# A change to a kernel

A Trainium2 kernel in Tile for eight cores. Each change is traced through the code before it is run; then its result is given, and at the end why.

## The inputs

From the reference program:

~~~python
D_MODEL = 1024
BATCH = 1
SEQ = 2048
DEPTH = 1
D_CONV = 512
CONV_K = 3
N_HEADS = 8
HEAD_DIM = 64
D_ATTN = N_HEADS * HEAD_DIM
N_IDX_HEADS = 8
IDX_DIM = 64
TOPK_MAX = 256
Q_BLOCK = 128
N_BUCKETS = 32
MAX_EXACT = 16
MAX_DISTANCE = 128
D_FF = -(-8 * D_MODEL // (3 * 256)) * 256
EPS = 1e-6
PROJ_SIZES = (
    D_CONV, D_CONV, D_CONV,
    D_ATTN, HEAD_DIM, HEAD_DIM,
    N_IDX_HEADS * IDX_DIM, IDX_DIM,
    N_IDX_HEADS,
    D_MODEL, D_MODEL,
)
N_PROJ = int(sum(PROJ_SIZES))
PROJ_SPLITS = [int(v) for v in np.cumsum(PROJ_SIZES)[:-1]]
kernel_name = "hybrid_shortconv_dsa_gated_block"
_drawn_inputs = setup_float32
def setup_float32(seed: int = 0) -> dict:
    key = jax.random.key(0)
    ks = jax.random.split(key, 16)
    f32 = jnp.float32
    nrm = lambda k, shape, scale: jax.random.normal(k, shape, f32) * scale
    return {
        "x": nrm(ks[0], (BATCH, SEQ, D_MODEL), 1.0),
        "g_mix": 1.0 + nrm(ks[1], (DEPTH, D_MODEL), 0.02),
        "w_in": nrm(ks[2], (DEPTH, D_MODEL, N_PROJ), D_MODEL ** -0.5),
        "b_gate": nrm(ks[3], (DEPTH, 2 * D_MODEL), 0.02),
        "conv_w": nrm(ks[4], (DEPTH, CONV_K, D_CONV), CONV_K ** -0.5),
        "w_branch_a": nrm(ks[5], (DEPTH, D_CONV, D_MODEL), D_CONV ** -0.5),
        "w_branch_b": nrm(ks[6], (DEPTH, D_ATTN, D_MODEL), D_ATTN ** -0.5),
        "w_out": nrm(ks[7], (DEPTH, D_MODEL, D_MODEL), D_MODEL ** -0.5),
        "rel_bias": nrm(ks[8], (N_BUCKETS, N_HEADS), 0.5),
        "g_ffn": 1.0 + nrm(ks[9], (DEPTH, D_MODEL), 0.02),
        "w_ffn_gate": nrm(ks[10], (DEPTH, D_MODEL, D_FF), D_MODEL ** -0.5),
        "w_ffn_up": nrm(ks[11], (DEPTH, D_MODEL, D_FF), D_MODEL ** -0.5),
        "w_ffn_down": nrm(ks[12], (DEPTH, D_FF, D_MODEL), D_FF ** -0.5),
        "g_final": 1.0 + nrm(ks[13], (D_MODEL,), 0.02),
    }
def setup_float32(seed=0):
    import zlib
    import numpy as np
    out = dict(_drawn_inputs(seed))
    spreads = {}
    factors = {'b_gate': 8.0, 'rel_bias': 3.096, 'g_ffn': 4.255, 'g_final': 2.743}
    for name, (base, spread) in spreads.items():
        noise = np.random.default_rng([zlib.crc32(name.encode()), seed]).standard_normal(out[name].shape)
        drawn = base * np.exp(spread * noise) if base else spread * noise
        out[name] = __import__('jax').numpy.asarray(drawn.astype(out[name].dtype))
    for name, factor in factors.items():
        out[name] = (out[name] * factor).astype(out[name].dtype)
    return out
def setup_inputs():
    return {k: jnp.asarray(v).astype(jnp.bfloat16) for k, v in setup_float32(0).items()}
~~~

## The kernel

This version passes the check below. Lines that stand in the diff are not repeated here, as marked.

~~~python
import math
import numpy as np
import ml_dtypes
import concourse.bass as bass
from concourse import mybir
BF = mybir.dt.bfloat16
F32 = mybir.dt.float32
F16 = mybir.dt.float16
ALU = mybir.AluOpType
AF = mybir.ActivationFunctionType
AX = mybir.AxisListType
S, D, H, DFF, TOPK = 2048, 1024, 8, 2816, 256
NFB = DFF // 128
EPS = 1e-6
BIG = 1e30
N_ITER = 10
GROUPS = [list(range(8))]
def input_shard_spec():
    return {}
def _bucket(n):
    n = np.maximum(n, 0)
    with np.errstate(divide="ignore"):
        large = 16 + (
            np.log(np.maximum(n, 1).astype(np.float32) / np.float32(16))
            / np.float32(math.log(8.0))
            * np.float32(16)
        ).astype(np.int32)
    return np.where(n < 16, n, np.minimum(large, 31))
def _tables():
    u = np.arange(-124, 260)
    oh = np.zeros((4, 32, u.size), np.float32)
    for i in range(4):
        bk = _bucket(i + 128 - u)
        oh[i] = bk[None, :] == np.arange(32)[:, None]
    oh = oh.reshape(128, u.size).astype(ml_dtypes.bfloat16)
    t = np.arange(S)
    n = (t + 1).astype(np.float64)
    big = n > TOPK
    k = np.where(big, TOPK, 1)
    tok = np.zeros((S, 8), np.float32)
    ncols = np.where(t < 1024, 1024.0, 2048.0)
    tok[:, 0] = ncols / n
    tok[:, 1] = np.sqrt((k - 1) / (n - k + 1)) * 1.001 + 1e-3
    tok[:, 2] = np.sqrt((n - k) / k) * 1.001 + 1e-3
    tok[:, 3] = np.where(big, 3e38, -1e20)
    tok[:, 4] = np.where(big, 1e-30, 1e6)
    tok[:, 5] = (t >= 2).astype(np.float32)
    pad = np.zeros((1, 15 * 128), np.float32)
    pad[:, : 7 * 128] = -BIG
    tri = np.where(np.arange(128)[None, :] > np.arange(128)[:, None], -BIG, 0.0)
    return oh, tok, pad.astype(ml_dtypes.bfloat16), tri.astype(ml_dtypes.bfloat16)
def kernel(tc, ins, outs):
    nc = tc.nc
    V, A, G, PE, SP = nc.vector, nc.scalar, nc.gpsimd, nc.tensor, nc.sync
    out = outs[0]
    x = ins["x"][0]
    w_in = ins["w_in"][0].rearrange("(c p) n -> p c n", p=128)
    wa_d = ins["w_branch_a"][0].rearrange("(c p) n -> p c n", p=128)
    wb_d = ins["w_branch_b"][0].rearrange("(c p) n -> p c n", p=128)
    wo_d = ins["w_out"][0].rearrange("(c p) n -> p c n", p=128)
    wg_d = ins["w_ffn_gate"][0].rearrange("(c p) n -> p c n", p=128)
    wu_d = ins["w_ffn_up"][0].rearrange("(c p) n -> p c n", p=128)
    wd_d = ins["w_ffn_down"][0].rearrange("(c p) n -> p c n", p=128)
    oh_np, tok_np, pad_np, tri_np = _tables()
    oh_d = nc.inline_tensor(oh_np, name="oh_tab")
    tok_d = nc.inline_tensor(tok_np, name="tok_tab")
    pad_d = nc.inline_tensor(pad_np, name="pad_tab")
    tri_d = nc.inline_tensor(tri_np, name="tri_tab")
    id_d = nc.inline_tensor(np.eye(128, dtype=np.float32).astype(ml_dtypes.bfloat16), name="id_tab")
    pid = nc.partition_id()
    from contextlib import ExitStack
    with ExitStack() as st:
        const = st.enter_context(tc.sbuf_pool(name="const", bufs=1))
        wp = st.enter_context(tc.sbuf_pool(name="wp", bufs=7))
        big = st.enter_context(tc.psum_pool(name="big", bufs=2))
        acc = st.enter_context(tc.psum_pool(name="acc", bufs=4))
        dram = st.enter_context(tc.tile_pool(name="dram", bufs=1, space=bass.MemoryType.DRAM))
        def cst(shape, dt, name):
            return const.tile(shape, dt, name=name)
        def pacc(shape=(128, 512), dt=F32):
# ... lines 81 to 144 stand in the diff
            rms(xs[s][:], gmix, hs[s][:], 128, f"m{s}")
            tp = pacc([128, 8, 128], BF)
            for c in range(8):
                PE.transpose(tp[:, c, :], hs[s][:, 128 * c : 128 * c + 128], ident[:])
            A.copy(hTv[:, :, s, 2:130], tp[:])
        rms(xh[:], gmix, hh[:], 4, "mh")
        tp = pacc([128, 8, 4], BF)
        for c in range(8):
            PE.transpose(tp[:, c, :], hh[:, 128 * c : 128 * c + 128], ident[0:4, 0:4])
        V.tensor_copy(hTv[:, :, :, 0:2], tp[:].rearrange("p c (s t) -> p c s t", s=2))
        def mm_cols(ps, wt, lo, n, halo=False):
            for c in range(8):
                PE.matmul(ps, wt[:, c, lo : lo + n], hT[:, c, :] if halo else hTv[:, c, :, 2:130], start=c == 0, stop=c == 7)
        mine = at([64, 3, 256], BF, "mine")
        every = at([64, 8, 3, 256], BF, "every", tag="T0")
        for i, lo in ((1, 640), (0, 0), (2, 64)):
            ps = pacc([64, 256])
            mm_cols(ps[:], w_kvi, lo, 64)
            (A.copy if i == 1 else V.tensor_copy)(mine[:, i, :], ps[:])
        cc_cm = tc.collective(replica_groups=GROUPS, shared_outs=[every[:]], sems=1)
        cc = cc_cm.__enter__()
        inc = cc.remote_dma_broadcast_einops(
            every[:].rearrange("p r i t -> p r (i t)"), mine[:].rearrange("p i t -> p (i t)"),
            remote_sem=cc.sems[0], repeat="R p f -> S p R f")
# ... lines 169 to 175 stand in the diff
            V.tensor_copy(iqT[:, b, :], ps[:])
        diag = at([128, 2, 8, 128], BF, "diag")
        iwt = at([128, 2, 8], F32, "iwt")
        for s in range(2):
            ps = pacc([128, 8])
            for c in range(8):
                PE.matmul(ps[:], hTv[:, c, s, 2:130], w_kvi[:, c, 704:712], start=c == 0, stop=c == 7)
# ... lines 183 to 287 stand in the diff
                    else:
                        V.tensor_scalar(r[:].rearrange("p a b -> p (a b)"), d[:], 0.0, None, ALU.max)
                    if g == ng - 1:
                        G.affine_select(r[:, :, 384:512], r[:, :, 384:512], pattern=[[0, 2], [-1, 128]], compare_op=ALU.is_ge, fill=0.0, base=0, channel_multiplier=1)
                    rts.append(r)
                for hp in range(4):
# ... lines 294 to 303 stand in the diff
            V.tensor_scalar(e2[:], e2[:], tk[:, 0:1], None, ALU.mult)
            V.tensor_tensor(sd[:], mu[:], mu[:], ALU.mult)
            V.tensor_tensor(e2[:], e2[:], sd[:], ALU.subtract)
            V.tensor_scalar(e2[:], e2[:], 0.0, None, ALU.max)
            G.tensor_tensor(sd[:], e2[:], phalf[:], ALU.pow)
            V.tensor_scalar(lo[:], sd[:], tk[:, 1:2], -1.0, ALU.mult, ALU.mult)
            V.tensor_tensor(lo[:], lo[:], mu[:], ALU.add)
            V.tensor_scalar(wd[:], tk[:, 1:2], tk[:, 2:3], None, ALU.add)
# ... lines 312 to 329 stand in the diff
                    V.tensor_scalar(dd[:], cnts[:, i : i + 1], float(TOPK), 0.5, ALU.is_ge, ALU.subtract)
                    V.scalar_tensor_tensor(y[:], dd[:], 2.0 ** -(i + 1), y[:], ALU.mult, ALU.add)
# ... lines 332 to 337 stand in the diff
                    A.activation(j8[:], s32[:], AF.Sign, bias=y[:], accum_out=cnts[:, i : i + 1])
                    V.tensor_scalar(dd[:], cnts[:, i : i + 1], float(2 * TOPK - W), 0.5, ALU.is_ge, ALU.subtract)
                    V.scalar_tensor_tensor(y[:], dd[:], -(2.0 ** -(i + 1)), y[:], ALU.mult, ALU.add)
                V.tensor_scalar(hi_[:], y[:], -1.0, 2.0 ** -(N_ITER + 1), ALU.mult, ALU.add)
                V.tensor_scalar(cnts[:], cnts[:], 0.5, float(W // 2), ALU.mult, ALU.add)
                cmp_src = s32
            c2 = small(f"c2{s}", N_ITER)
            chi = small(f"chi{s}")
            V.scalar_tensor_tensor(c2[:], cnts[:], float(TOPK), cnts[:], ALU.is_lt, ALU.mult)
            V.tensor_reduce(chi[:], c2[:], AX.X, ALU.max)
            V.tensor_scalar(chi[:], chi[:], -1.0, float(TOPK - 1), ALU.mult, ALU.add)
            V.tensor_scalar(chi[:], chi[:], 7.0, None, ALU.min)
            vm = at([128, W], F32, f"vm{s}", tag=("T5", "T0")[s])
            v8 = small(f"v8{s}", 8)
            V.scalar_tensor_tensor(vm[:], cmp_src[:], hi_[:], s32[:], ALU.is_lt, ALU.mult)
            V.max(v8[:], vm[:])
            V.scalar_tensor_tensor(v8[:], iota8[:], chi[:], v8[:], ALU.is_ge, ALU.mult)
            thr = small(f"thr{s}")
            V.tensor_reduce(thr[:], v8[:], AX.X, ALU.max)
            V.tensor_tensor(thr[:], thr[:], tk[:, 3:4], ALU.min)
            sel = at([128, W], BF, f"sel{s}", tag=("T7", "TL0")[s])
            V.tensor_scalar(sel[:], s32[:], thr[:], None, ALU.is_ge)
            mT = at([128, W // 128, 128], BF, f"mT{s}", tag=("T8", "T4")[s])
            for q in range(W // 1024):
# ... lines 362 to 386 stand in the diff
            o = [pacc([128, 4, 65]) for _ in range(2)]
            for c in range(nch):
                near = nch - 1 - c
                L = pbig()
                for par in range(2):
                    Lp = L[:, 512 * par : 512 * par + 512]
# ... lines 393 to 399 stand in the diff
                A.activation(p[:].rearrange("p h t -> p (h t)"), L[:], AF.Exp)
                V.tensor_tensor(pm[:], p[:], selT[s][:, c, None, :].broadcast_to([128, 8, 128]), ALU.mult)
                for par in range(2):
# ... lines 403 to 409 stand in the diff
            ps = pacc([128, 4, 128], BF)
# ... lines 411 to 442 stand in the diff
            wg = wload(wg_d[:, :, 512 * q : 512 * q + n], 8, n)
            wu = wload(wu_d[:, :, 512 * q : 512 * q + n], 8, n)
            for b in range(0, n // 128, 2):
                pg, pu = pacc([128, 2, 256]), pacc([128, 2, 256])
                for w, p in ((wg, pg), (wu, pu)):
                    for e in range(2):
                        for c in range(8):
                            PE.matmul(p[:, e, :], w[:, c, 128 * (b + e) : 128 * (b + e) + 128], h2T[:, c].rearrange("p s t -> p (s t)"), start=c == 0, stop=c == 7)
                f = 4 * q + b
                sg = ffp.tile([128, 2, 256], F32, name="sg", tag="sg", bufs=2)
# ... lines 453 to 459 stand in the diff
                for f in range(NFB):
                    PE.matmul(ps[:, 512 * n : 512 * n + 512], ff[:, f, 128 * s : 128 * s + 128], wds[f // 4][:, f % 4, 512 * n : 512 * n + 512], start=f == 0, stop=f == NFB - 1)
            x2 = ffp.tile([128, D], F32, name=f"x2{s}")
            o = ffp.tile([128, D], BF, name=f"o{s}")
# ... lines 464 to 469 stand in the diff
~~~

## The check

Each version is built for the chip and then run in the instruction-level simulator with its race detector on. The run must end, and the outputs must be finite and agree with the reference within bounds. A version can fail by a data race, a semaphore race, a deadlock, NaN or inf, wrong values, a read of memory that it has not written, or a refusal by the build. The simulator fills memory that was never written with NaN and refuses most reads of bytes that still belong to an earlier tile. Tile gives a tile its slot at its first write; tiles of one tag take their slots in the order in which the code first writes them, while other ready work may be reordered; a deadlock over slots is found when the kernel is built.

## Change 1, to the kernel above

~~~diff
--- before.py
+++ after.py
@@ -81,64 +81,68 @@
             return acc.tile(list(shape), dt, name="acc", tag="acc")
         def pbig():
             return big.tile([128, 1024], F32, name="big", tag="big")
-        xs = [cst([128, D], BF, f"x{s}") for s in range(2)]
-        xh = cst([4, D], BF, "xh")
-        ident = cst([128, 128], BF, "ident")
-        gmix = cst([128, D], BF, "gmix")
-        gffn = cst([128, D], BF, "gffn")
-        gfin = cst([128, D], BF, "gfin")
-        tok = [cst([128, 8], F32, f"tok{s}") for s in range(2)]
-        for s in range(2):
-            SP.dma_start(out=xs[s][:], in_=x[bass.ds(pid * 128 + 1024 * s, 128), :])
-        A.dma_start(out=xh[0:2, :], in_=x[bass.ds((pid * 128 + 2046) % 2048, 2), :])
-        A.dma_start(out=xh[2:4, :], in_=x[bass.ds(pid * 128 + 1022, 2), :])
-        A.dma_start(out=gmix[:], in_=ins["g_mix"][0].partition_broadcast(128))
-        A.dma_start(out=ident[:], in_=id_d[:, :])
-        for s in range(2):
-            A.dma_start(out=tok[s][:], in_=tok_d[bass.ds(pid * 128 + 1024 * s, 128), :])
+        att_cm = tc.sbuf_pool(name="att", bufs=1)
+        att = att_cm.__enter__()
+        def at(shape, dt, name, **kw):
+            return att.tile(shape, dt, name=name, **kw)
         def wload(src, c, n):
             t = wp.tile([128, c, n], BF, name="w", tag="w")
             SP.dma_start(out=t[:], in_=src)
             return t
-        att_cm = tc.sbuf_pool(name="att", bufs=1)
-        att = att_cm.__enter__()
-        def at(shape, dt, name, **kw):
-            return att.tile(shape, dt, name=name, **kw)
+        xs = [cst([128, D], BF, f"x{s}") for s in range(2)]
+        xh = at([4, D], BF, "xh", tag="T7")
+        ident = cst([128, 128], BF, "ident")
+        gmix = const.tile([128, D], BF, name="gmix", tag="gmix")
+        gffn = cst([128, D], BF, "gffn")
+        tok = [cst([128, 8], F32, f"tok{s}") for s in range(2)]
+        padrow = at([1, 1024], BF, "padrow", tag="T5")
+        ones1 = cst([1, 128], BF, "ones1")
+        tri = cst([128, 128], BF, "tri")
+        ohs = at([128, oh_np.shape[1]], BF, "ohs")
+        rel4 = cst([128, 8], BF, "rel4")
+        r31 = cst([128, 8], BF, "r31")
+        prow = cst([28, 128], BF, "prow")
+        mhalf = cst([128, 1], F32, "mhalf")
+        phalf = cst([128, 1], F32, "phalf")
+        iota8 = cst([128, 8], F32, "iota8")
+        hflag = cst([128, 1], F32, "hflag")
         w_kvi = at([128, 8, 712], BF, "w_kvi", tag="T6")
+        V.memset(mhalf[:], -0.5)
+        V.memset(phalf[:], 0.5)
+        V.memset(ones1[:], 1.0)
+        for s in range(2):
+            SP.dma_start(out=xs[s][:], in_=x[bass.ds(pid * 128 + 1024 * s, 128), :])
+        A.dma_start(out=gmix[:], in_=ins["g_mix"][0].partition_broadcast(128))
+        A.dma_start(out=ident[:], in_=id_d[:, :])
         SP.dma_start(out=w_kvi[:], in_=w_in[:, :, 2048:2760])
         w_q = wload(w_in[:, :, 1536:2048], 8, 512)
-        padrow = cst([1, 1024], BF, "padrow")
-        ones1 = cst([1, 128], BF, "ones1")
-        tri = cst([128, 128], BF, "tri")
+        w_cc = wload(w_in[:, :, 512:1024], 8, 512)
+        w_cx = wload(w_in[:, :, 1024:1536], 8, 512)
+        w_cb = wload(w_in[:, :, 0:512], 8, 512)
+        G.dma_start(out=xh[0:2, :], in_=x[bass.ds((pid * 128 + 2046) % 2048, 2), :])
+        G.dma_start(out=xh[2:4, :], in_=x[bass.ds(pid * 128 + 1022, 2), :])
+        for s in (1, 0):
+            G.dma_start(out=tok[s][:], in_=tok_d[bass.ds(pid * 128 + 1024 * s, 128), :])
         G.dma_start(out=padrow[:], in_=pad_d[:, bass.ds(pid * 128, 1024)])
         G.dma_start(out=tri[:], in_=tri_d[:, :])
-        V.memset(ones1[:], 1.0)
-        ohs = at([128, oh_np.shape[1]], BF, "ohs")
         G.dma_start(out=ohs[:], in_=oh_d[:, :])
-        rel4 = cst([128, 8], BF, "rel4")
         for i in range(4):
             G.dma_start(out=rel4[32 * i : 32 * i + 32, :], in_=ins["rel_bias"][:, :])
-        r31 = cst([128, 8], BF, "r31")
         G.dma_start(out=r31[:], in_=ins["rel_bias"][31, :].partition_broadcast(128))
-        prow = cst([28, 128], BF, "prow")
         G.dma_start(out=prow[0:12, :], in_=ins["conv_w"][0].rearrange("k (c p) -> (k c) p", p=128))
         G.dma_start(out=prow[12:28, :], in_=ins["b_gate"][0].rearrange("(c p) -> c p", p=128))
+        G.dma_start(out=hflag[:], in_=tok_d[bass.ds(pid * 128, 1), 5].partition_broadcast(128))
         G.dma_start(out=gffn[:], in_=ins["g_ffn"][0].partition_broadcast(128))
-        G.dma_start(out=gfin[:], in_=ins["g_final"][:].partition_broadcast(128))
-        mhalf = cst([128, 1], F32, "mhalf")
-        V.memset(mhalf[:], -0.5)
-        iota8 = cst([128, 8], F32, "iota8")
         G.iota(iota8[:], pattern=[[1, 8]], base=0, channel_multiplier=0, allow_small_or_imprecise_dtypes=True)
-        junk = cst([128, D], BF, "junk")
         def rms(src, gb, dst, p, tag):
             ss = cst([128, 1], F32, f"ss{tag}")
             rs = cst([128, 1], F32, f"rs{tag}")
-            A.activation(junk[:p, :], src, AF.Square, accum_out=ss[:p, :])
+            A.activation(dst, src, AF.Square, accum_out=ss[:p, :])
             V.tensor_scalar(ss[:p, :], ss[:p, :], 1.0 / D, EPS, ALU.mult, ALU.add)
             G.tensor_tensor(rs[:p, :], ss[:p, :], mhalf[:p, :], ALU.pow)
             V.scalar_tensor_tensor(dst, src, rs[:p, :], gb[:p, :], ALU.mult, ALU.mult)
         hs = [cst([128, D], BF, f"h{s}") for s in range(2)]
-        hh = cst([4, D], BF, "hh")
+        hh = at([4, D], BF, "hh", tag="T8")
         hT = cst([128, 8, 260], BF, "hT")
         hTv = hT[:].rearrange("p c (s t) -> p c s t", s=2)
         for s in range(2):
@@ -169,7 +173,6 @@
         cc.wait_inc(cc.sems[0], 16, acquire=[every[:]])
         cc_cm.__exit__(None, None, None)
         iqT = at([128, 4, 256], BF, "iqT")
-        qT = at([128, 4, 256], BF, "qT")
         for b in range(4):
             ps = pacc([128, 256])
             mm_cols(ps[:], w_kvi, 128 + 128 * b, 128)
@@ -183,105 +186,40 @@
             V.tensor_copy(iwt[:, s, :], ps[:])
             for h in range(8):
                 V.tensor_scalar(diag[:, s, h, :], ident[:], iwt[:, s, h : h + 1], None, ALU.mult)
-        for b in range(4):
-            ps = pacc([128, 256])
-            mm_cols(ps[:], w_q, 128 * b, 128)
-            A.mul(qT[:, b, :], ps[:], 0.125)
-        rdiff = cst([128, 8], F32, "rdiff")
-        rhi = cst([128, 8], BF, "rhi")
-        rlo = cst([128, 8], BF, "rlo")
-        V.tensor_tensor(rdiff[:], rel4[:], r31[:], ALU.subtract)
-        V.tensor_copy(rhi[:], rdiff[:])
-        V.tensor_tensor(rlo[:], rdiff[:], rhi[:], ALU.subtract)
-        bd = cst([128, 2, 4, 8], BF, "bd")
-        V.memset(bd[:], 0.0)
-        for i in range(4):
-            V.tensor_copy(bd[32 * i : 32 * i + 32, 0, i, :], rhi[32 * i : 32 * i + 32, :])
-            V.tensor_copy(bd[32 * i : 32 * i + 32, 1, i, :], rlo[32 * i : 32 * i + 32, :])
-        biasT = at([128, 2, 2, 2, 4, 128], BF, "biasT")
-        for j in range(2):
-            for q in range(4):
-                ps = pacc([128, 8, 2, 4, 8])
-                for g in range(8):
-                    tg = 8 * q + g
-                    o = 124 + 128 * (1 - j) - 4 * tg
-                    PE.matmul(ps[:, g], ohs[:, o : o + 128], bd[:].rearrange("p a i h -> p (a i h)"), start=g == 0, stop=g == 7, skip_group_check=True)
-                for hl in range(2):
-                    for par in range(2):
-                        o_ap = biasT[:, hl, j, par, :, 32 * q : 32 * q + 32].rearrange("p h (g i) -> p g i h", i=4)
-                        V.tensor_copy(o_ap, ps[:, :, hl, :, par::2])
-        pT = cst([128, 28], F32, "pT")
-        ps = pacc([128, 28], BF)
-        PE.transpose(ps[:], prow[:], ident[0:28, 0:28])
-        V.tensor_copy(pT[:], ps[:])
-        w_cc = wload(w_in[:, :, 512:1024], 8, 512)
-        w_cx = wload(w_in[:, :, 1024:1536], 8, 512)
-        w_cb = wload(w_in[:, :, 0:512], 8, 512)
-        yaT = cst([128, 4, 256], BF, "yaT")
-        for b in range(4):
-            px, pc, pb = pacc([128, 260]), pacc([128, 260]), pacc([128, 2, 128])
-            mm_cols(px[:], w_cx, 128 * b, 128, halo=True)
-            mm_cols(pc[:], w_cc, 128 * b, 128, halo=True)
-            mm_cols(pb[:], w_cb, 128 * b, 128)
-            cx = const.tile([128, 260], F32, name="cx", tag="cx", bufs=2)
-            u = const.tile([128, 2, 130], F32, name="u", tag="u", bufs=2)
-            y = const.tile([128, 2, 128], F32, name="y", tag="y", bufs=2)
-            A.copy(cx[:], px[:])
-            V.tensor_tensor(u[:].rearrange("p s t -> p (s t)"), pc[:], cx[:], ALU.mult)
-            if b == 0:
-                hflag = cst([128, 1], F32, "hflag")
-                G.dma_start(out=hflag[:], in_=tok_d[bass.ds(pid * 128, 1), 5].partition_broadcast(128))
-            V.tensor_scalar(u[:, 0, 0:2], u[:, 0, 0:2], hflag[:], None, ALU.mult)
-            V.tensor_scalar(y[:], u[:, :, 0:128], pT[:, b : b + 1], None, ALU.mult)
-            V.scalar_tensor_tensor(y[:], u[:, :, 1:129], pT[:, 4 + b : 5 + b], y[:], ALU.mult, ALU.add)
-            V.scalar_tensor_tensor(y[:], u[:, :, 2:130], pT[:, 8 + b : 9 + b], y[:], ALU.mult, ALU.add)
-            V.tensor_tensor(yaT[:, b, :].rearrange("p (s t) -> p s t", s=2), pb[:], y[:], ALU.mult)
         NB = 23
-        lin = [at([128, NB * 128], BF, f"lin{i}", tag=f"TL{i}") for i in range(2)]
-        lv = at([64, NB * 128], BF, "lv", tag="T3")
-        win = [at([128, 2048], BF, f"win{i}") for i in range(2)]
-        wv = at([64, 2048], BF, "wv", tag="T4")
         vpid = nc.vector.partition_id()
         ev = every[:].rearrange("p r i (s t) -> p i s r t", s=2)
-        for i in (1, 0):
-            G.memset(lin[i][:, 0 : 7 * 128], 0.0)
+        wins = {}
+        def window(i):
+            li = at([128, NB * 128], BF, f"lin{i}", tag=f"TL{i}")
+            w = at([128, 2048], BF, f"win{i}")
+            G.memset(li[:, 0 : 7 * 128], 0.0)
             for half in range(2):
                 for s in range(2):
-                    o = lin[i][64 * half : 64 * half + 64, (7 + 8 * s) * 128 : (15 + 8 * s) * 128].rearrange("p (r t) -> p r t", t=128)
-                    (V.tensor_copy if half == 0 else A.copy)(o, ev[:, i, s])
-            V.tensor_copy(win[i][:], lin[i][:, bass.ds(vpid * 128, 2048)])
-        G.memset(lv[:, 0 : 7 * 128], 0.0)
-        for s in range(2):
-            o = lv[:, (7 + 8 * s) * 128 : (15 + 8 * s) * 128].rearrange("p (r t) -> p r t", t=128)
-            A.copy(o, ev[:, 2, s])
-        V.tensor_copy(wv[:], lv[:, bass.ds(vpid * 128, 2048)])
-        vw = at([128, 16, 65], BF, "vw")
-        V.memset(vw[:, :, 64:65], 1.0)
-        for q in range(2):
-            ps = pacc([128, 8, 64], BF)
-            for g in range(8):
-                c = 8 * q + g
-                PE.transpose(ps[:, g, :], wv[:, 128 * c : 128 * c + 128], ident[0:64, 0:64])
-            A.copy(vw[:, 8 * q : 8 * q + 8, 0:64], ps[:])
+                    o = li[64 * half : 64 * half + 64, (7 + 8 * s) * 128 : (15 + 8 * s) * 128].rearrange("p (r t) -> p r t", t=128)
+                    (A.copy if half == 1 and s == 1 else V.tensor_copy)(o, ev[:, i, s])
+            V.tensor_copy(w[:], li[:, bass.ds(vpid * 128, 2048)])
+            wins[i] = w
+        window(1)
         selT = [None, None]
         def small(name, n=1):
             return at([128, n], F32, name)
-        def index(s):
+        raws, stats = {}, {}
+        def scores(s):
             W = 1024 * (s + 1)
             ng = W // 512
-            tk = tok[s]
+            raw = at([128, W], F32, f"raw{s}", tag=("T3", "T6")[s])
+            raws[s] = raw
             st6 = at([128, ng, 6], F32, f"st6{s}")
             mv = small(f"mv{s}", 2)
-            scs = []
             for g in range(ng):
                 sc = pacc()
-                scs.append(sc)
                 rts = []
                 for hp in range(4):
                     d = pbig()
                     for par in range(2):
                         PE.matmul(d[:, 512 * par : 512 * par + 512], iqT[64 * par : 64 * par + 64, hp, 128 * s : 128 * s + 128],
-                                  win[1][64 * par : 64 * par + 64, 512 * g : 512 * g + 512], start=True, stop=True)
+                                  wins[1][64 * par : 64 * par + 64, 512 * g : 512 * g + 512], start=True, stop=True)
                     r = att.tile([128, 2, 512], BF, name="r", tag="r", bufs=6)
                     if hp % 2 == 0:
                         A.activation(r[:].rearrange("p a b -> p (a b)"), d[:], AF.Relu)
@@ -294,10 +232,16 @@
                     for par in range(2):
                         PE.matmul(sc[:], diag[:, s, 2 * hp + par, :], rts[hp][:, par, :], start=hp == 0 and par == 0, stop=hp == 3 and par == 1, skip_group_check=True)
                 V.bn_stats(st6[:, g, :], sc[:])
+                if g < 2:
+                    PE.matmul(sc[:], ones1[:], padrow[:, 512 * g : 512 * g + 512], start=False, stop=True, skip_group_check=True)
+                if g == ng - 1:
+                    PE.matmul(sc[:, 384:512], ident[:], tri[:], start=False, stop=True, skip_group_check=True)
+                A.copy(raw[:, 512 * g : 512 * g + 512], sc[:])
             V.bn_aggr(mv[:], st6[:].rearrange("p g s -> p (g s)"))
-            for g in range(min(2, ng)):
-                PE.matmul(scs[g][:], ones1[:], padrow[:, 512 * g : 512 * g + 512], start=False, stop=True, skip_group_check=True)
-            PE.matmul(scs[ng - 1][:, 384:512], ident[:], tri[:], start=False, stop=True, skip_group_check=True)
+            stats[s] = mv
+        def topk(s):
+            W = 1024 * (s + 1)
+            tk, mv, raw = tok[s], stats[s], raws[s]
             mu, e2, sd, lo, hi, wd, sa, sb = (small(f"{n}{s}") for n in ("mu", "e2", "sd", "lo", "hi", "wd", "sa", "sb"))
             V.tensor_scalar(mu[:], mv[:, 0:1], tk[:, 0:1], None, ALU.mult)
             V.scalar_tensor_tensor(e2[:], mv[:, 0:1], mv[:, 0:1], mv[:, 1:2], ALU.mult, ALU.add)
@@ -312,18 +256,16 @@
             V.tensor_scalar(wd[:], wd[:], sd[:], tk[:, 4:5], ALU.mult, ALU.add)
             V.reciprocal(sa[:], wd[:])
             V.tensor_scalar(sb[:], lo[:], sa[:], -1.0, ALU.mult, ALU.mult)
-            s32 = at([128, W], F32, f"s32_{s}", tag=("T3", "T6")[s])
-            for g in range(ng):
-                A.activation(s32[:, 512 * g : 512 * g + 512], scs[g][:], AF.Identity, bias=sb[:], scale=sa[:])
             y = small(f"y{s}")
             cnts = small(f"cn{s}", N_ITER)
             dd = small(f"dd{s}")
             hi_ = small(f"hy{s}")
             if s == 1:
                 s16 = at([128, W], F16, "s16", tag="TL1")
-                for g in range(ng):
-                    V.tensor_scalar(s16[:, 512 * g : 512 * g + 512], s32[:, 512 * g : 512 * g + 512], -8.0, None, ALU.max)
                 j16 = at([128, W], F16, "j16", tag="T0")
+                A.activation(s16[:], raw[:], AF.Relu, bias=sb[:], scale=sa[:])
+                s32 = raw
+                A.activation(s32[:], raw[:], AF.Relu, bias=sb[:], scale=sa[:])
                 V.memset(y[:], 0.5)
                 for i in range(N_ITER):
                     V.tensor_scalar(j16[:], s16[:], y[:], 0.0, ALU.is_ge, ALU.add, accum_out=cnts[:, i : i + 1])
@@ -332,6 +274,8 @@
                 V.tensor_scalar(hi_[:], y[:], 2.0 ** -(N_ITER + 1), None, ALU.add)
                 cmp_src = s16
             else:
+                s32 = raw
+                A.activation(s32[:], raw[:], AF.Identity, bias=sb[:], scale=sa[:])
                 j8 = at([128, W], BF, "j8", tag="T5")
                 V.memset(y[:], -0.5)
                 for i in range(N_ITER):
@@ -362,25 +306,60 @@
                 ps = pacc([128, 8, 128], BF)
                 for g in range(8):
                     PE.transpose(ps[:, g, :], sel[:, 1024 * q + 128 * g : 1024 * q + 128 * g + 128], ident[:])
-                A.copy(mT[:, 8 * q : 8 * q + 8, :], ps[:])
+                (A.copy if q == 0 else V.tensor_copy)(mT[:, 8 * q : 8 * q + 8, :], ps[:])
             selT[s] = mT
-        phalf = cst([128, 1], F32, "phalf")
-        V.memset(phalf[:], 0.5)
-        index(1)
-        index(0)
-        w_a = wload(wa_d, 4, 1024)
-        w_g = [wload(w_in[:, :, 2760 + 512 * i : 3272 + 512 * i], 8, 512) for i in range(4)]
-        gate = cst([128, 16, 256], BF, "gate")
-        for b in range(16):
+        scores(1)
+        scores(0)
+        topk(1)
+        topk(0)
+        qT = at([128, 4, 256], BF, "qT")
+        for b in range(4):
             ps = pacc([128, 256])
-            mm_cols(ps[:], w_g[b // 4], 128 * (b % 4), 128)
-            A.activation(gate[:, b, :], ps[:], AF.Sigmoid, bias=pT[:, 12 + b : 13 + b])
-        mg = cst([128, 8, 256], BF, "mg")
-        for b in range(8):
-            ps = pacc([128, 256])
-            for c in range(4):
-                PE.matmul(ps[:], w_a[:, c, 128 * b : 128 * b + 128], yaT[:, c, :], start=c == 0, stop=c == 3)
-            V.tensor_tensor(gate[:, b, :], gate[:, b, :], ps[:], ALU.mult)
+            mm_cols(ps[:], w_q, 128 * b, 128)
+            A.mul(qT[:, b, :], ps[:], 0.125)
+        window(0)
+        lv = at([64, NB * 128], BF, "lv", tag="T3")
+        wv = at([64, 2048], BF, "wv", tag="T4")
+        G.memset(lv[:, 0 : 7 * 128], 0.0)
+        for s in range(2):
+            o = lv[:, (7 + 8 * s) * 128 : (15 + 8 * s) * 128].rearrange("p (r t) -> p r t", t=128)
+            A.copy(o, ev[:, 2, s])
+        V.tensor_copy(wv[:], lv[:, bass.ds(vpid * 128, 2048)])
+        vw = at([128, 16, 65], BF, "vw")
+        V.memset(vw[:, :, 64:65], 1.0)
+        for q in range(2):
+            ps = pacc([128, 8, 64], BF)
+            for g in range(8):
+                c = 8 * q + g
+                PE.transpose(ps[:, g, :], wv[:, 128 * c : 128 * c + 128], ident[0:64, 0:64])
+            A.copy(vw[:, 8 * q : 8 * q + 8, 0:64], ps[:])
+        rdiff = cst([128, 8], F32, "rdiff")
+        rhi = cst([128, 8], BF, "rhi")
+        rlo = cst([128, 8], BF, "rlo")
+        V.tensor_tensor(rdiff[:], rel4[:], r31[:], ALU.subtract)
+        V.tensor_copy(rhi[:], rdiff[:])
+        V.tensor_tensor(rlo[:], rdiff[:], rhi[:], ALU.subtract)
+        bd = cst([128, 2, 4, 8], BF, "bd")
+        V.memset(bd[:], 0.0)
+        for i in range(4):
+            V.tensor_copy(bd[32 * i : 32 * i + 32, 0, i, :], rhi[32 * i : 32 * i + 32, :])
+            V.tensor_copy(bd[32 * i : 32 * i + 32, 1, i, :], rlo[32 * i : 32 * i + 32, :])
+        biasT = at([128, 2, 2, 2, 4, 128], BF, "biasT")
+        for j in range(2):
+            for q in range(4):
+                ps = pacc([128, 8, 2, 4, 8])
+                for g in range(8):
+                    tg = 8 * q + g
+                    o = 124 + 128 * (1 - j) - 4 * tg
+                    PE.matmul(ps[:, g], ohs[:, o : o + 128], bd[:].rearrange("p a i h -> p (a i h)"), start=g == 0, stop=g == 7, skip_group_check=True)
+                for hl in range(2):
+                    for par in range(2):
+                        o_ap = biasT[:, hl, j, par, :, 32 * q : 32 * q + 32].rearrange("p h (g i) -> p g i h", i=4)
+                        V.tensor_copy(o_ap, ps[:, :, hl, :, par::2])
+        pT = cst([128, 28], F32, "pT")
+        ps = pacc([128, 28], BF)
+        PE.transpose(ps[:], prow[:], ident[0:28, 0:28])
+        V.tensor_copy(pT[:], ps[:])
         attnT = cst([128, 4, 256], BF, "attnT")
         def attend(s):
             nch = 8 * (s + 1)
@@ -393,7 +372,7 @@
                     if near < 2:
                         for hl in range(2):
                             PE.matmul(Lp, ident[:], biasT[:, hl, near, par].rearrange("p h t -> p (h t)"), start=hl == 0, stop=False, skip_group_check=True)
-                    PE.matmul(Lp, win[0][64 * par : 64 * par + 64, 128 * c : 128 * c + 128],
+                    PE.matmul(Lp, wins[0][64 * par : 64 * par + 64, 128 * c : 128 * c + 128],
                               qT[64 * par : 64 * par + 64, :, 128 * s : 128 * s + 128], start=near >= 2, stop=True, skip_group_check=True)
                 p = att.tile([128, 8, 128], BF, name="p", tag="r", bufs=6)
                 pm = att.tile([128, 8, 128], BF, name="pm", tag="r", bufs=6)
@@ -403,7 +382,7 @@
                     for hp in range(4):
                         PE.matmul(o[par][:, hp, :], pm[:, 4 * par + hp, :], vw[:, c, :], start=c == 0 and hp == 0, stop=c == nch - 1, skip_group_check=True)
             rec = at([128, 2, 4], F32, f"rec{s}")
-            on = at([128, 4, 2, 64], BF, f"on{s}")
+            on = at([128, 4, 2, 64], BF, f"on{s}", tag="r", bufs=6)
             for par in range(2):
                 V.reciprocal(rec[:, par, :], o[par][:, :, 64])
                 V.tensor_tensor(on[:, :, par, :], o[par][:, :, 0:64], rec[:, par, :, None].broadcast_to([128, 4, 64]), ALU.mult)
@@ -411,32 +390,71 @@
             for hp in range(4):
                 PE.transpose(ps[:, hp, :], on[:, hp].rearrange("p a d -> p (a d)"), ident[:])
             V.tensor_copy(attnT[:, :, 128 * s : 128 * s + 128], ps[:])
-        attend(0)
-        attend(1)
-        att_cm.__exit__(None, None, None)
-        ffp = st.enter_context(tc.sbuf_pool(name="ffp", bufs=1))
-        w_b = wload(wb_d, 4, 1024)
-        w_o = [wload(wo_d[:, :, 512 * i : 512 * i + 512], 8, 512) for i in range(2)]
+        yaT = cst([128, 4, 256], BF, "yaT")
+        for b in range(4):
+            px, pc, pb = pacc([128, 260]), pacc([128, 260]), pacc([128, 2, 128])
+            mm_cols(px[:], w_cx, 128 * b, 128, halo=True)
+            mm_cols(pc[:], w_cc, 128 * b, 128, halo=True)
+            mm_cols(pb[:], w_cb, 128 * b, 128)
+            cx = const.tile([128, 260], F32, name="cx", tag="cx", bufs=2)
+            u = const.tile([128, 2, 130], F32, name="u", tag="u", bufs=2)
+            y = const.tile([128, 2, 128], F32, name="y", tag="y", bufs=2)
+            A.copy(cx[:], px[:])
+            V.tensor_tensor(u[:].rearrange("p s t -> p (s t)"), pc[:], cx[:], ALU.mult)
+            V.tensor_scalar(u[:, 0, 0:2], u[:, 0, 0:2], hflag[:], None, ALU.mult)
+            V.tensor_scalar(y[:], u[:, :, 0:128], pT[:, b : b + 1], None, ALU.mult)
+            V.scalar_tensor_tensor(y[:], u[:, :, 1:129], pT[:, 4 + b : 5 + b], y[:], ALU.mult, ALU.add)
+            V.scalar_tensor_tensor(y[:], u[:, :, 2:130], pT[:, 8 + b : 9 + b], y[:], ALU.mult, ALU.add)
+            V.tensor_tensor(yaT[:, b, :].rearrange("p (s t) -> p s t", s=2), pb[:], y[:], ALU.mult)
+        w_a = wload(wa_d, 4, 1024)
+        w_g = [wload(w_in[:, :, 2760 + 512 * i : 3272 + 512 * i], 8, 512) for i in range(4)]
+        pTh = cst([128, 16], F32, "pTh")
+        V.tensor_scalar(pTh[:], pT[:, 12:28], 0.5, None, ALU.mult)
+        gate = cst([128, 16, 256], BF, "gate")
+        for b in range(16):
+            ps = pacc([128, 256])
+            mm_cols(ps[:], w_g[b // 4], 128 * (b % 4), 128)
+            A.activation(gate[:, b, :], ps[:], AF.Tanh, bias=pTh[:, b : b + 1], scale=0.5)
+            if b % 4 == 3:
+                V.tensor_scalar(gate[:, b - 3 : b + 1, :], gate[:, b - 3 : b + 1, :], 0.5, 0.5, ALU.mult, ALU.add)
+        mg = cst([128, 8, 256], BF, "mg")
         for b in range(8):
             ps = pacc([128, 256])
             for c in range(4):
-                PE.matmul(ps[:], w_b[:, c, 128 * b : 128 * b + 128], attnT[:, c, :], start=c == 0, stop=c == 3)
-            t = const.tile([128, 256], F32, name="mt", tag="mt", bufs=2)
-            V.tensor_tensor(t[:], gate[:, 8 + b, :], ps[:], ALU.mult)
-            V.tensor_tensor(mg[:, b, :], t[:], gate[:, b, :], ALU.add)
-        x1 = [ffp.tile([128, D], F32, name=f"x1{s}") for s in range(2)]
-        h2T = ffp.tile([128, 8, 2, 128], BF, name="h2T")
-        for s in range(2):
-            ps = pbig()
+                PE.matmul(ps[:], w_a[:, c, 128 * b : 128 * b + 128], yaT[:, c, :], start=c == 0, stop=c == 3)
+            V.tensor_tensor(gate[:, b, :], gate[:, b, :], ps[:], ALU.mult)
+        w_b = wload(wb_d, 4, 1024)
+        w_o = [wload(wo_d[:, :, 512 * i : 512 * i + 512], 8, 512) for i in range(2)]
+        x1 = [cst([128, D], F32, f"x1{s}") for s in range(2)]
+        h2T = cst([128, 8, 2, 128], BF, "h2T")
+        def post(s):
+            sl = slice(128 * s, 128 * s + 128)
+            for b in range(0, 8, 4):
+                ps = pacc([128, 4, 128])
+                for e in range(4):
+                    for c in range(4):
+                        PE.matmul(ps[:, e, :], w_b[:, c, 128 * (b + e) : 128 * (b + e) + 128], attnT[:, c, sl], start=c == 0, stop=c == 3)
+                t = const.tile([128, 4, 128], F32, name="mt", tag="mt", bufs=1)
+                V.tensor_tensor(t[:], gate[:, 8 + b : 12 + b, sl], ps[:], ALU.mult)
+                V.tensor_tensor(mg[:, b : b + 4, sl], t[:], gate[:, b : b + 4, sl], ALU.add)
             for n in range(2):
+                ps = pacc()
                 for c in range(8):
-                    PE.matmul(ps[:, 512 * n : 512 * n + 512], mg[:, c, 128 * s : 128 * s + 128], w_o[n][:, c, :], start=c == 0, stop=c == 7)
-            V.tensor_tensor(x1[s][:], ps[:], xs[s][:], ALU.add)
+                    PE.matmul(ps[:], mg[:, c, sl], w_o[n][:, c, :], start=c == 0, stop=c == 7)
+                V.tensor_tensor(x1[s][:, 512 * n : 512 * n + 512], ps[:], xs[s][:, 512 * n : 512 * n + 512], ALU.add)
             rms(x1[s][:], gffn, hs[s][:], 128, f"f{s}")
             tp = pacc([128, 8, 128], BF)
             for c in range(8):
                 PE.transpose(tp[:, c, :], hs[s][:, 128 * c : 128 * c + 128], ident[:])
             A.copy(h2T[:, :, s, :], tp[:])
+        attend(0)
+        attend(1)
+        post(0)
+        post(1)
+        att_cm.__exit__(None, None, None)
+        gfin = const.tile([128, D], BF, name="gfin", tag="gmix")
+        G.dma_start(out=gfin[:], in_=ins["g_final"][:].partition_broadcast(128))
+        ffp = st.enter_context(tc.sbuf_pool(name="ffp", bufs=1))
         ff = ffp.tile([128, NFB, 256], BF, name="ff")
         for q in range(6):
             n = min(512, DFF - 512 * q)
@@ -453,7 +471,7 @@
                 A.activation(sg[:], pg[:], AF.Silu)
                 V.tensor_tensor(ff[:, f : f + 2, :], sg[:], pu[:], ALU.mult)
         wds = [wload(wd_d[:, 4 * q : min(4 * q + 4, NFB), :], min(4, NFB - 4 * q), 1024) for q in range(6)]
-        fin = [dram.tile([8, 128, D], BF, name=f"fin{s}") for s in range(2)]
+        fin = [ffp.tile([128, 8, D], BF, name=f"fin{s}") for s in range(2)]
         for s in range(2):
             ps = pbig()
             for n in range(2):
@@ -464,6 +482,6 @@
             V.tensor_tensor(x2[:], ps[:], x1[s][:], ALU.add)
             rms(x2[:], gfin, o[:], 128, f"o{s}")
             with tc.collective(replica_groups=GROUPS, shared_outs=[fin[s][:]], sems=1) as c2:
-                c2.remote_dma_broadcast_einops(fin[s][:], o[:], remote_sem=c2.sems[0], repeat="R p f -> S R p f")
+                c2.remote_dma_broadcast_einops(fin[s][:], o[:], remote_sem=c2.sems[0], repeat="R p f -> S p R f")
                 c2.wait_inc(c2.sems[0], 16, acquire=[fin[s][:]])
-            SP.dma_start(out=out[0, 1024 * s : 1024 * s + 1024, :], in_=fin[s][:].rearrange("r p f -> (r p) f"))
+            SP.dma_start(out=out[0, 1024 * s : 1024 * s + 1024, :].rearrange("(r p) f -> p r f", p=128), in_=fin[s][:])
~~~

### Trace

1. The hunks, in order.
 - Setup: the pool `att` opens earlier. `xh` moves to tag T7, `hh` to T8, `padrow` to T5. `gfin` leaves setup and later shares tag `gmix`. `junk` goes, and `rms` squares into `dst`. Loads are reordered, and `w_cc`, `w_cx`, `w_cb` load early. `phalf` and `hflag` move up.
 - After the collective: `qT` is no longer declared there.
 - Middle: the q projection, bias, conv, lin0 and v window blocks are cut. `window(i)` takes tag TL0 or TL1, and only `window(1)` runs early. `index` splits into `scores` (raw0 in T3, raw1 in T6) and `topk`. Pad and tri matmuls move inside the g loop.
 - topk: `s32 = raw` is rescaled in place. `s16` is produced by Relu.
 - After topk: `qT`, `window(0)`, `lv` (T3), `wv` (T4), `vw`, bias and `pT` follow.
 - attend: `wins[0]`; `on` moves to tag r.
 - Tail: conv, gates by Tanh, `post(s)`, `gfin`; `fin` becomes an SBUF tile.

2. Setup. Does `rms` writing `dst` twice break anything? Square writes `dst` on ScalarE, and `scalar_tensor_tensor` then overwrites it from `src`. It is a tracked WAW on the same tile, and `src` differs from `dst` in each printed call. It closes. `hh` in T8 and `xh` in T7 are last read by the halo rms and transposes, before `mT0` and `sel0` take those tags. `padrow` in T5 is last read by the padding matmuls of `scores(0)`, before `j8`.

3. Space, in bytes per partition.
 - const: xs 4096, gmix and gffn 4096, hs 4096, hT 4160, yaT 2048, cx/u/y 6208, gate 8192, mg 4096, attnT 2048, x1 8192, h2T 4096, mt 2048, and about 2000 of small tiles; about 55400.
 - wp: 7 × 8192 = 57344.
 - att: T0 12288, TL0 and TL1 11776, the two win tiles 8192, T3 5888, T6 11392, T4 4096, T5 4096, T7 and T8 4096, r 12288, mine 1536, iqT and qT 4096, diag 4096, biasT 8192, vw 2080, ohs 768, and about 1440 of small tiles; about 96300.
 - The total is about 209,000. The Trainium skill's SBUF page leaves about 208 KiB usable, 212,992 bytes. It fits narrowly, and `ffp` (about 60 KB) opens only after `att` has closed.

4. Scores. `bn_stats` reads `sc` before the pad matmul, then pad and tri matmuls accumulate, then `A.copy` writes raw. For s=0, g=1 takes both the pad and the tri matmul; for s=1, g=0 and 1 take the pad and g=3 the tri. The group's `start` matmul covers all 512 columns of the bank, so under the PSUM page's rule the later `start=False` writes add. Each `sc` now lives one trip, which is lighter on the four acc slots. Four `r` tiles per trip fit the six slots. It closes.

5. topk values. For s=1 every token has n > 256, and `lo` is the lower bound on the threshold, so Relu only flattens scores below the searched interval to 0. Masked -1e30 also becomes 0. Then `vm`, `thr` and `sel` compare within (0, 1]. For s=0 Identity is kept, so tokens with few keys keep their -1e20 threshold route. No value fault appears there.

6. Tag lists, from the order of first writes in code: `window(1)`, `scores(1)`, `scores(0)`, `topk(1)`, `topk(0)`, `qT`, `window(0)`, `lv`, `wv`.
 - T0: every, j16, vm1 (`tag=("T5", "T0")[s]` with s=1).
 - T3: raw0, lv.
 - T4: mT1 (`("T8", "T4")[s]`), wv.
 - T5: padrow, j8, vm0.
 - T6: w_kvi, raw1.
 - T7: xh, sel0.
 - T8: hh, mT0.
 - TL0: sel1 (`("T7", "TL0")[s]`), lin0.
 - TL1: lin1, s16.
 The pool has `bufs=1`, so each of these tags has one slot. A later tile of a tag waits for the release of the earlier one, and the release depends on all its accessors.

7. T6: the last readers of `w_kvi` are the `iqT` and `iwt` matmuls. Those feed `scores` and need nothing of raw1. It closes. TL1: lin1 is last read by the copy into `win1`, before s16. It closes. T3: raw0 must be released before `lv`; its last readers are in `topk(0)`, which uses T5, T7 and T8 only, so that edge alone makes no cycle.

8. T0: who still reads `every` when `j16` is first written? `ev` is a view of `every`. `window(0)` reads it through `ev[:, 0, s]`, and `A.copy(o, ev[:, 2, s])` reads it for `lv`. Both come after `topk(1)`. So the first write of `j16`, in `V.tensor_scalar(j16[:], s16[:], ...)`, waits for those readers. Can `window(0)` run ahead of `topk(1)`? It needs `lin0` in TL0, whose first write `G.memset(li[:, 0 : 7 * 128], 0.0)` comes after sel1 in tag order. sel1 is written from `thr`, which comes from vm1 and `cnts`, and `cnts` is the accumulator output of the j16 instructions. The chain closes on itself: j16 waits for the release of every, that waits for the `window(0)` copies, those wait for lin0, lin0 for the release of sel1, sel1 for j16. This is a cycle with no free edge.

9. T4: is there a second one? `wv` is first written after mT1. `selT[1]` is mT1, read in `attend(1)` by the `V.tensor_tensor(pm[:], p[:], selT[s]...)` line, so mT1 is released only after attend(1) has multiplied its masks. For s=1 there are 16 chunks, and each chunk's `pm` is then consumed by `PE.matmul(o[par]..., vw[:, c, :])`. The `pm` and `p` tiles share six `r` slots, so about three chunks may run before a slot must be freed by a matmul that reads `vw`. `vw` is filled by transposes of `wv`. So wv waits for mT1, mT1 for chunk 15's mask, that chunk for slots, the slots for `vw`, `vw` for wv. A second cycle, independent of the first. In the earlier code `wv` and `lin` were written before `topk`, and `every` was fully read by then, so neither existed.

10. Could the order be escaped by reordering ready work? No: nothing in either cycle is ready, since each link is a slot wait or a data dependency, and first writes of one tag keep code order.

11. Rest. `wp` has 7 slots: w_q, three conv weights, w_a and w_g[0..1] fill it, and w_g[2] waits for w_q, whose reader precedes; no cycle. The Tanh gate is 0.5·tanh(0.5x + 0.5b) + 0.5, equal to the sigmoid. `gfin` follows the last read of `gmix`. `fin` as [128, 8, D] with `"S p R f"` matches the output rearrange `p r f`.

12. Weighing: values, space and legality close. Two slot cycles follow from the printed tags on every schedule. The first met is T0 with TL0 at `j16`; T4 follows behind it. A deadlock over slots is found when the kernel is built, before any data moves, so the forecast is a deadlock at the build.

Verdict before the run: it deadlocks (chance of passing: 3 in 100).

### Result

The version deadlocked.

~~~text
concourse.bass_interp.DeadlockException: Deadlock detected!
Tile w_1100 (needed by I-1101, InstDMACopy from kernel.py::90) is waiting for a slot of tag 'w' (without tag= or offset=, a tile's tag is its name) of pool 'wp' (bufs=7); all of that tag's slots are held by w_1094, w_1096, w_1098, w_146, w_148, w_150, w_152.
Tile j16_583 (needed by I-587, InstTensorScalarPtr from kernel.py::271) is waiting for a slot of tag 'T0' of pool 'att' (bufs=1); all of that tag's slots are held by every_224.
If the tiles on a line above must be live at the same time, raise bufs= for their tag or give some of them another tag.
Core 0, ins I-588, InstTensorScalarPtr from kernel.py::272 deadlocked waiting for instruction I-587, InstTensorScalarPtr from kernel.py::271 to complete in instruction I-588
Core 0, ins I-589, InstTensorScalarPtr from kernel.py::273 deadlocked waiting for instruction I-588, InstTensorScalarPtr from kernel.py::272 to complete in instruction I-589
Core 0, ins I-589, InstTensorScalarPtr from kernel.py::273 deadlocked waiting for instruction I-587, InstTensorScalarPtr from kernel.py::271 to complete in instruction I-589
Core 0, ins I-590, InstTensorScalarPtr from kernel.py::271 deadlocked waiting for instruction I-589, InstTensorScalarPtr from kernel.py::273 to complete in instruction I-590
Core 0, ins I-590, InstTensorScalarPtr from kernel.py::271 deadlocked waiting for instruction I-587, InstTensorScalarPtr from kernel.py::271 to complete in instruction I-590
Core 0, ins I-591, InstTensorScalarPtr from kernel.py::272 deadlocked waiting for instruction I-589, InstTensorScalarPtr from kernel.py::273 to complete in instruction I-591
Core 0, ins I-591, InstTensorScalarPtr from kernel.py::272 deadlocked waiting for instruction I-588, InstTensorScalarPtr from kernel.py::272 to complete in instruction I-591
[cut]
~~~

## Trying a fix

Step 8 found it: j16_583 waits for T0 (bufs=1), held by every_224; w_1100 waits behind it. Step 9's T4 cycle is mended too. The repair moves j16 to TL0, vm1 to biasT and wv to T5, so neither every nor mT1 blocks an earlier need.

~~~diff
--- before.py
+++ after.py
@@ -263,5 +263,5 @@
             if s == 1:
                 s16 = at([128, W], F16, "s16", tag="TL1")
-                j16 = at([128, W], F16, "j16", tag="T0")
+                j16 = at([128, W], F16, "j16", tag="TL0")
                 A.activation(s16[:], raw[:], AF.Relu, bias=sb[:], scale=sa[:])
                 s32 = raw
@@ -292,5 +292,5 @@
             V.tensor_scalar(chi[:], chi[:], -1.0, float(TOPK - 1), ALU.mult, ALU.add)
             V.tensor_scalar(chi[:], chi[:], 7.0, None, ALU.min)
-            vm = at([128, W], F32, f"vm{s}", tag=("T5", "T0")[s])
+            vm = at([128, W], F32, f"vm{s}", tag=("T5", "biasT")[s])
             v8 = small(f"v8{s}", 8)
             V.scalar_tensor_tensor(vm[:], cmp_src[:], hi_[:], s32[:], ALU.is_lt, ALU.mult)
@@ -320,5 +320,5 @@
         window(0)
         lv = at([64, NB * 128], BF, "lv", tag="T3")
-        wv = at([64, 2048], BF, "wv", tag="T4")
+        wv = at([64, 2048], BF, "wv", tag="T5")
         G.memset(lv[:, 0 : 7 * 128], 0.0)
         for s in range(2):
~~~

TL0 now carries j16, sel1, lin0; biasT carries vm1, then the bias; T5 ends with vm0, wv. Each earlier tile finishes before the next is needed, and every and mT1 keep their slots alone. No tag grows: 4096 fits in TL0 and T5, 8192 equals biasT. The total stays near 209,300 of about 212,800 bytes. The risk is a value fault that the deadlock hid; passing is likelier. Chance of passing: 77 in 100.

The patched version passed the check.

The patched version passed in the simulator and was not run on a chip. The run confirms that the three moves together remove the deadlock, but tests no move alone. The patch cures the fault and keeps the change's late `window(0)` and v block. It gives up sharing: of the printed tiles only `every` uses T0 and only `mT1` uses T4, while the `biasT` copies now wait for `vm1`. The code shows no further place to mend.

## Why change 1 failed

A slot passes on only after the last use of its tile, and tiles of one tag are first written in code order. So no reader of the old tile may depend on the new one. This comes from the check's terms and `bufs=1` in the `att_cm` line.

Before the change, `window(0)`'s copies and the v copy stood ahead of the `index` calls, so `every` was fully read before `j16`, and `wv` was written before `mT1`. After it, `j16` waits for `every`, whose remaining readers in `window(0)` wait for `lin0`; `lin0` waits for `sel1`, and `sel1` for the counts of the `j16` instructions.

On a chip. The build stops while the instructions are being ordered, so no program exists and nothing reaches a chip.

The trace in hindsight. Step 8 decided it. Step 9's cycle is real in the printed order, but "about three chunks may run" is miscounted: `p` is freed by the mask multiply, so with six slots from a free pool five chunks can be masked before a missing `vw` stops them (four held `pm`, plus the fifth `p` and `pm`). The stall would also begin in `attend(0)`, which takes `r` slots first, not only at "chunk 15's mask" of `attend(1)`. No run shows this T4 cycle separately; the patched version lacks it, as `wv` now follows `vm0` in T5 and no longer waits for `mT1`. Step 11's "no cycle" for `wp` stands: that wait is downstream.

To carry over. When work that reads a tile is moved later in a kernel whose tags share slots, list each tag's first writes in the new code order and check that no use of the old tile depends on the new tile that takes its slot, through data, through slot waits or through a chain of both.
